# Rebalancing of the expert-gather schedule: more chunks in the early stage, more value chunks on the Vector engine, and top-k ranges tied to the early count

A Trainium2 kernel in raw Bass, reviewed for correctness before it was run.

## The reference

~~~python
import jax, jax.numpy as jnp
from jax import lax
import numpy as np
import math
D_MODEL = 1024
BATCH = 1
SEQ = 512
DEPTH = 1
N_META = 16
POOL_WIDTH = D_MODEL // 2
POOL_WINDOWS = (2, 4, 8, 16)
POOL_GROUP = POOL_WIDTH // len(POOL_WINDOWS)
N_HEADS = 8
HEAD_DIM = 64
ATTN_WIDTH = N_HEADS * HEAD_DIM
Q_BLOCK = 128
RMS_EPS = 1e-6
IN_SIZES = (POOL_WIDTH, POOL_WIDTH, ATTN_WIDTH, ATTN_WIDTH, ATTN_WIDTH, ATTN_WIDTH, N_HEADS, D_MODEL, D_MODEL)
N_IN = 2 * POOL_WIDTH + 4 * ATTN_WIDTH + N_HEADS + 2 * D_MODEL
def _split_points():
    pts, acc = [], 0
    for s in IN_SIZES[:-1]:
        acc += s
        pts.append(acc)
    return pts
def rmsnorm(x, g):
    xf = x.astype(jnp.float32)
    xf = xf * lax.rsqrt(jnp.mean(xf * xf, axis=-1, keepdims=True) + RMS_EPS)
    return (xf * g.astype(jnp.float32)).astype(x.dtype)
def causal_multiscale_pool(u, pool_w, pool_scale):
    B, L, _ = u.shape
    groups = jnp.split(u, len(POOL_WINDOWS), axis=-1)
    pos = jnp.arange(L, dtype=jnp.float32)[:, None]
    pooled = []
    for w, ug in zip(POOL_WINDOWS, groups):
        uf = ug.astype(jnp.float32)
        c = jnp.cumsum(uf, axis=1)
        c_prev = jnp.pad(c, ((0, 0), (w, 0), (0, 0)))[:, :L]
        count = jnp.minimum(pos + 1.0, float(w))
        pooled.append((c - c_prev) / count - uf)
    p = jnp.stack(pooled, axis=2).astype(u.dtype)
    y = jnp.einsum('blgc,gcd->blgd', p, pool_w)
    return y.reshape(B, L, POOL_WIDTH) * pool_scale
def forgetting_attention(q, k, v, log_f):
    B, L, H, Dh = q.shape
    pad = (Q_BLOCK - L % Q_BLOCK) % Q_BLOCK
    padw = ((0, 0), (pad, 0), (0, 0), (0, 0))
    qp, kp, vp = jnp.pad(q, padw), jnp.pad(k, padw), jnp.pad(v, padw)
    c = jnp.cumsum(log_f, axis=1)
    c = jnp.transpose(jnp.pad(c, ((0, 0), (pad, 0), (0, 0))), (0, 2, 1))
    Lp = L + pad
    scale = 1.0 / np.sqrt(HEAD_DIM)
    outs = []
    for i in range(Lp // Q_BLOCK):
        q0, q1 = i * Q_BLOCK, (i + 1) * Q_BLOCK
        qb, kb, vb = qp[:, q0:q1], kp[:, :q1], vp[:, :q1]
        s = jnp.einsum('bqhd,bkhd->bhqk', qb, kb).astype(jnp.float32) * scale
        s = s + c[:, :, q0:q1, None] - c[:, :, None, :q1]
        q_idx = jnp.arange(q0, q1)[:, None]
        k_idx = jnp.arange(q1)[None, :]
        valid = (k_idx <= q_idx) & ((k_idx >= pad) | (k_idx == q_idx))
        s = jnp.where(valid, s, -jnp.inf)
        p = jax.nn.softmax(s, axis=-1)
        outs.append(jnp.einsum('bhqk,bkhd->bqhd', p.astype(vb.dtype), vb))
    o = jnp.concatenate(outs, axis=1)[:, pad:]
    return o
def hybrid_layer(x, norm_g, w_in, b_forget, pool_w, pool_scale, w_up_pool, w_up_attn, w_out):
    B, L, _ = x.shape
    h = rmsnorm(x, norm_g)
    proj = jnp.einsum('bld,dn->bln', h, w_in)
    u_pool, z_pool, q, k, v, z_attn, f_logit, g_pool, g_attn = jnp.split(proj, _split_points(), axis=-1)
    y_pool = causal_multiscale_pool(u_pool, pool_w, pool_scale) * jax.nn.silu(z_pool)
    q = q.reshape(B, L, N_HEADS, HEAD_DIM)
    k = k.reshape(B, L, N_HEADS, HEAD_DIM)
    v = v.reshape(B, L, N_HEADS, HEAD_DIM)
    log_f = jax.nn.log_sigmoid((f_logit + b_forget).astype(jnp.float32))
    y_attn = forgetting_attention(q, k, v, log_f).reshape(B, L, ATTN_WIDTH) * jax.nn.silu(z_attn)
    merged = (jax.nn.sigmoid(g_pool) * jnp.einsum('blc,cd->bld', y_pool, w_up_pool)
              + jax.nn.sigmoid(g_attn) * jnp.einsum('blc,cd->bld', y_attn, w_up_attn))
    return x + jnp.einsum('bld,de->ble', merged, w_out)
def first_inputs(seed: int = 0) -> dict:
    key = jax.random.key(seed)
    ks = jax.random.split(key, 12)
    f0 = sum(IN_SIZES[:6])
    x = jax.random.normal(ks[0], (BATCH, SEQ, D_MODEL), jnp.float32)
    meta_tokens = jax.random.normal(ks[1], (N_META, D_MODEL), jnp.float32)
    norm_g = 1.0 + 0.02 * jax.random.normal(ks[2], (DEPTH, D_MODEL), jnp.float32)
    w_in = jax.random.normal(ks[3], (DEPTH, D_MODEL, N_IN), jnp.float32) * D_MODEL ** -0.5
    w_in = w_in.at[:, :, f0:f0 + N_HEADS].multiply(0.1)
    b_forget = (jnp.linspace(1.0, 6.0, N_HEADS, dtype=jnp.float32)[None, :]
                + 0.1 * jax.random.normal(ks[4], (DEPTH, N_HEADS), jnp.float32))
    pool_w = jax.random.normal(ks[5], (DEPTH, len(POOL_WINDOWS), POOL_GROUP, POOL_GROUP), jnp.float32) * POOL_GROUP ** -0.5
    pool_scale = 1.0 + 0.1 * jax.random.normal(ks[6], (DEPTH, POOL_WIDTH), jnp.float32)
    w_up_pool = jax.random.normal(ks[7], (DEPTH, POOL_WIDTH, D_MODEL), jnp.float32) * POOL_WIDTH ** -0.5
    w_up_attn = jax.random.normal(ks[8], (DEPTH, ATTN_WIDTH, D_MODEL), jnp.float32) * ATTN_WIDTH ** -0.5
    w_out = jax.random.normal(ks[9], (DEPTH, D_MODEL, D_MODEL), jnp.float32) * D_MODEL ** -0.5
    final_norm_g = 1.0 + 0.02 * jax.random.normal(ks[10], (D_MODEL,), jnp.float32)
    return {"x": x, "meta_tokens": meta_tokens, "norm_g": norm_g, "w_in": w_in,
            "b_forget": b_forget, "pool_w": pool_w, "pool_scale": pool_scale,
            "w_up_pool": w_up_pool, "w_up_attn": w_up_attn, "w_out": w_out,
            "final_norm_g": final_norm_g}
def first_block(x, meta_tokens, norm_g, w_in, b_forget, pool_w, pool_scale, w_up_pool, w_up_attn, w_out, final_norm_g):
    B = x.shape[0]
    meta = jnp.broadcast_to(meta_tokens.astype(x.dtype)[None], (B, N_META, D_MODEL))
    h = jnp.concatenate([meta, x], axis=1)
    for l in range(DEPTH):
        h = hybrid_layer(h, norm_g[l], w_in[l], b_forget[l], pool_w[l], pool_scale[l],
                         w_up_pool[l], w_up_attn[l], w_out[l])
    h = rmsnorm(h, final_norm_g)
    return h[:, N_META:]
CHUNK = 64
TOKEN_BLOCK = 128
EPS = 1e-6
SB_HEADS = 8
SB_HEAD_DIM = 64
SB_WIDTH = SB_HEADS * SB_HEAD_DIM
MLA_HEADS = 8
MLA_NOPE_DIM = 64
MLA_ROPE_DIM = 32
MLA_QK_DIM = MLA_NOPE_DIM + MLA_ROPE_DIM
MLA_V_DIM = 64
MLA_Q_RANK = 384
MLA_KV_RANK = 256
MLA_WIDTH = MLA_HEADS * MLA_V_DIM
ROPE_THETA = 10000.0
MIX_WIDTH = SB_WIDTH + MLA_WIDTH
IN_SPLITS = (SB_WIDTH, 2 * SB_WIDTH, 3 * SB_WIDTH,
             3 * SB_WIDTH + MLA_Q_RANK,
             3 * SB_WIDTH + MLA_Q_RANK + MLA_KV_RANK)
IN_PROJ_WIDTH = 3 * SB_WIDTH + MLA_Q_RANK + MLA_KV_RANK + MLA_ROPE_DIM
PEER_HEADS = 8
PEER_N_KEYS = 128
PEER_N_EXPERTS = PEER_N_KEYS * PEER_N_KEYS
PEER_KEY_DIM = 256
PEER_HALF_DIM = PEER_KEY_DIM // 2
PEER_TOPK = 16
def rms_norm(x, g):
    xf = x.astype(jnp.float32)
    y = xf * lax.rsqrt(jnp.mean(xf * xf, axis=-1, keepdims=True) + EPS)
    return (y * g.astype(jnp.float32)).astype(x.dtype)
def rope(x, pos):
    r = x.shape[-1]
    half = r // 2
    inv_freq = 1.0 / (ROPE_THETA ** (jnp.arange(half, dtype=jnp.float32) * (2.0 / r)))
    ang = pos.astype(jnp.float32)[..., None] * inv_freq
    cos = jnp.cos(ang)[:, :, None, :]
    sin = jnp.sin(ang)[:, :, None, :]
    xf = x.astype(jnp.float32)
    x1, x2 = xf[..., :half], xf[..., half:]
    out = jnp.concatenate([x1 * cos - x2 * sin, x1 * sin + x2 * cos], axis=-1)
    return out.astype(x.dtype)
def to_query_blocks(q):
    b, s, h, d = q.shape
    return q.reshape(b, s // Q_BLOCK, Q_BLOCK, h, d).transpose(1, 0, 3, 2, 4)
def from_query_blocks(o):
    nb, b, qb, h, d = o.shape
    return o.transpose(1, 0, 2, 3, 4).reshape(b, nb * qb, h * d)
def stick_breaking_attention(q, k, v):
    b, s, h, d = q.shape
    nb = s // Q_BLOCK
    scale = d ** -0.5
    kpos = jnp.arange(s)
    def block(args):
        qi, bi = args
        z = jnp.einsum('bhqd,bshd->bhqs', qi, k,
                       preferred_element_type=jnp.float32) * scale
        qpos = bi * Q_BLOCK + jnp.arange(Q_BLOCK)
        strict = kpos[None, :] < qpos[:, None]
        log_fail = jnp.where(strict, jax.nn.log_sigmoid(-z), 0.0)
        later = lax.cumsum(log_fail, axis=3, reverse=True) - log_fail
        a = jnp.where(strict, jnp.exp(jax.nn.log_sigmoid(z) + later), 0.0)
        return jnp.einsum('bhqs,bshd->bqhd', a.astype(v.dtype), v)
    out = lax.map(block, (to_query_blocks(q), jnp.arange(nb)))
    return from_query_blocks(out)
def chunk_causal_softmax_attention(q, k, v):
    b, s, h, dq = q.shape
    nb = s // Q_BLOCK
    scale = dq ** -0.5
    kchunk = jnp.arange(s) // CHUNK
    def block(args):
        qi, bi = args
        sc = jnp.einsum('bhqd,bshd->bhqs', qi, k,
                        preferred_element_type=jnp.float32) * scale
        qchunk = (bi * Q_BLOCK + jnp.arange(Q_BLOCK)) // CHUNK
        allowed = kchunk[None, :] <= qchunk[:, None]
        p = jax.nn.softmax(jnp.where(allowed, sc, -jnp.inf), axis=-1)
        return jnp.einsum('bhqs,bshd->bqhd', p.astype(v.dtype), v)
    out = lax.map(block, (to_query_blocks(q), jnp.arange(nb)))
    return from_query_blocks(out)
def peer_ffn(h, w_q, sub_keys, u, v):
    b, s, d = h.shape
    nb = (b * s) // TOKEN_BLOCK
    k = PEER_TOPK
    def block(xt):
        q = (xt @ w_q).reshape(TOKEN_BLOCK, PEER_HEADS, 2, PEER_HALF_DIM)
        sc = jnp.einsum('thcd,chnd->thcn', q, sub_keys,
                        preferred_element_type=jnp.float32)
        top_s, top_i = lax.top_k(sc, k)
        cand_s = top_s[:, :, 0, :, None] + top_s[:, :, 1, None, :]
        cand_i = top_i[:, :, 0, :, None] * PEER_N_KEYS + top_i[:, :, 1, None, :]
        best_s, best_pos = lax.top_k(cand_s.reshape(TOKEN_BLOCK, PEER_HEADS, k * k), k)
        idx = jnp.take_along_axis(cand_i.reshape(TOKEN_BLOCK, PEER_HEADS, k * k),
                                  best_pos, axis=-1)
        g = jax.nn.softmax(best_s, axis=-1)
        pre = jnp.einsum('td,thkd->thk', xt, u[idx], preferred_element_type=jnp.float32)
        coef = (g * jax.nn.gelu(pre, approximate=False)).astype(v.dtype)
        return jnp.einsum('thk,thkd->td', coef, v[idx])
    out = lax.map(block, h.reshape(nb, TOKEN_BLOCK, d))
    return out.reshape(b, s, d)
def second_inputs(seed: int = 0) -> dict:
    key = jax.random.key(seed)
    ks = jax.random.split(key, 20)
    f32 = jnp.float32
    def w(k_, shape, fan_in):
        return jax.random.normal(k_, shape, f32) * (fan_in ** -0.5)
    def gain(k_, shape):
        return 1.0 + 0.02 * jax.random.normal(k_, shape, f32)
    x = jax.random.normal(ks[0], (BATCH, SEQ, D_MODEL), f32)
    offset = jax.random.randint(ks[1], (BATCH, 1), 0, 1024, dtype=jnp.int32)
    positions = (offset + jnp.arange(SEQ, dtype=jnp.int32)[None, :]).astype(jnp.int32)
    return {
        "x": x,
        "positions": positions,
        "attn_norm": gain(ks[2], (DEPTH, D_MODEL)),
        "w_in": w(ks[3], (DEPTH, D_MODEL, IN_PROJ_WIDTH), D_MODEL),
        "cq_norm": gain(ks[4], (DEPTH, MLA_Q_RANK)),
        "w_uq": w(ks[5], (DEPTH, MLA_Q_RANK, MLA_HEADS * MLA_QK_DIM), MLA_Q_RANK),
        "ckv_norm": gain(ks[6], (DEPTH, MLA_KV_RANK)),
        "w_ukv": w(ks[7], (DEPTH, MLA_KV_RANK, MLA_HEADS * (MLA_NOPE_DIM + MLA_V_DIM)), MLA_KV_RANK),
        "q_norm": gain(ks[8], (DEPTH, MLA_QK_DIM)),
        "k_norm": gain(ks[9], (DEPTH, MLA_QK_DIM)),
        "sb_out_norm": gain(ks[10], (DEPTH, SB_WIDTH)),
        "mla_out_norm": gain(ks[11], (DEPTH, MLA_WIDTH)),
        "w_o": w(ks[12], (DEPTH, MIX_WIDTH, D_MODEL), MIX_WIDTH),
        "ffn_norm": gain(ks[13], (DEPTH, D_MODEL)),
        "peer_w_q": w(ks[14], (DEPTH, D_MODEL, PEER_HEADS * PEER_KEY_DIM), D_MODEL),
        "peer_sub_keys": w(ks[15], (DEPTH, 2, PEER_HEADS, PEER_N_KEYS, PEER_HALF_DIM), PEER_HALF_DIM),
        "peer_u": w(ks[16], (DEPTH, PEER_N_EXPERTS, D_MODEL), D_MODEL),
        "peer_v": w(ks[17], (DEPTH, PEER_N_EXPERTS, D_MODEL), D_MODEL),
    }
def second_block(x, positions, attn_norm, w_in, cq_norm, w_uq, ckv_norm, w_ukv, q_norm, k_norm,
              sb_out_norm, mla_out_norm, w_o, ffn_norm, peer_w_q, peer_sub_keys, peer_u, peer_v):
    b, s, _ = x.shape
    for l in range(DEPTH):
        h = rms_norm(x, attn_norm[l])
        proj = h @ w_in[l]
        sb_q, sb_k, sb_v, cq, ckv, k_pe = jnp.split(proj, IN_SPLITS, axis=-1)
        sb = stick_breaking_attention(sb_q.reshape(b, s, SB_HEADS, SB_HEAD_DIM),
                                      sb_k.reshape(b, s, SB_HEADS, SB_HEAD_DIM),
                                      sb_v.reshape(b, s, SB_HEADS, SB_HEAD_DIM))
        q = (rms_norm(cq, cq_norm[l]) @ w_uq[l]).reshape(b, s, MLA_HEADS, MLA_QK_DIM)
        kv = (rms_norm(ckv, ckv_norm[l]) @ w_ukv[l]).reshape(b, s, MLA_HEADS, MLA_NOPE_DIM + MLA_V_DIM)
        k_nope, v = kv[..., :MLA_NOPE_DIM], kv[..., MLA_NOPE_DIM:]
        k_rot = jnp.broadcast_to(k_pe[:, :, None, :], (b, s, MLA_HEADS, MLA_ROPE_DIM))
        k = jnp.concatenate([k_nope, k_rot], axis=-1)
        q = rms_norm(q, q_norm[l])
        k = rms_norm(k, k_norm[l])
        q = jnp.concatenate([q[..., :MLA_NOPE_DIM], rope(q[..., MLA_NOPE_DIM:], positions)], axis=-1)
        k = jnp.concatenate([k[..., :MLA_NOPE_DIM], rope(k[..., MLA_NOPE_DIM:], positions)], axis=-1)
        mla = chunk_causal_softmax_attention(q, k, v)
        mixed = jnp.concatenate([rms_norm(sb, sb_out_norm[l]),
                                 rms_norm(mla, mla_out_norm[l])], axis=-1)
        x = x + mixed @ w_o[l]
        x = x + peer_ffn(rms_norm(x, ffn_norm[l]), peer_w_q[l], peer_sub_keys[l],
                         peer_u[l], peer_v[l])
    return x
def setup_inputs(seed=0):
    out = dict(first_inputs(seed))
    for name, value in second_inputs(seed + 1).items():
        if name != "x":
            out[name + "_2"] = value
    return out
def reference(
    x, meta_tokens, norm_g, w_in, b_forget, pool_w, pool_scale, w_up_pool, w_up_attn, w_out,
    final_norm_g, positions_2, attn_norm_2, w_in_2, cq_norm_2, w_uq_2, ckv_norm_2, w_ukv_2,
    q_norm_2, k_norm_2, sb_out_norm_2, mla_out_norm_2, w_o_2, ffn_norm_2, peer_w_q_2,
    peer_sub_keys_2, peer_u_2, peer_v_2,
):
    x = first_block(
        x, meta_tokens, norm_g, w_in, b_forget, pool_w, pool_scale, w_up_pool, w_up_attn, w_out,
        final_norm_g,
    )
    return second_block(
        x, positions_2, attn_norm_2, w_in_2, cq_norm_2, w_uq_2, ckv_norm_2, w_ukv_2, q_norm_2,
        k_norm_2, sb_out_norm_2, mla_out_norm_2, w_o_2, ffn_norm_2, peer_w_q_2, peer_sub_keys_2,
        peer_u_2, peer_v_2,
    )
_drawn_inputs = setup_inputs
def setup_inputs(seed=0):
    import zlib
    import numpy as np
    out = dict(_drawn_inputs(seed))
    spreads = {}
    factors = {'norm_g': 5.179,
     'attn_norm_2': 2.85,
     'cq_norm_2': 5.763,
     'ckv_norm_2': 3.749,
     'q_norm_2': 5.486,
     'k_norm_2': 6.265,
     'sb_out_norm_2': 5.436,
     'mla_out_norm_2': 5.411,
     'ffn_norm_2': 8.0,
     'peer_w_q_2': 5.318,
     'peer_sub_keys_2': 5.292,
     'peer_u_2': 5.856,
     'peer_v_2': 5.298}
    for name, (base, spread) in spreads.items():
        noise = np.random.default_rng([zlib.crc32(name.encode()), seed]).standard_normal(out[name].shape)
        drawn = base * np.exp(spread * noise) if base else spread * noise
        out[name] = __import__('jax').numpy.asarray(drawn.astype(out[name].dtype))
    for name, factor in factors.items():
        out[name] = (out[name] * factor).astype(out[name].dtype)
    return out
~~~

## The kernel before

This version passed the check below.

Parts that the change does not touch are left out, as marked.

~~~python
from contextlib import ExitStack
from itertools import chain
import numpy as np
import concourse.bass as bass
from concourse import mybir
ALU = mybir.AluOpType
ACT = mybir.ActivationFunctionType
F32 = mybir.dt.float32
BF16 = mybir.dt.bfloat16
U32 = mybir.dt.uint32
I32 = mybir.dt.int32
U16 = mybir.dt.uint16
AX = mybir.AxisListType.X
P = 128
D = 1024
T = 512
NT = T // P
META = 16
L = META + T
KC = D // P
H = 8
HD = 64
CH = T // P
EPS = 1e-6
NEG = -1e30
BELOW = -3e38
CQ, CKV, ROPE = 384, 256, 32
LAT = CQ + CKV + ROPE
QK = 96
NK = 128
TOPK = 16
INV_FREQ = 1.0 / (np.float32(10000.0) ** (np.arange(ROPE // 2, dtype=np.float32) * np.float32(2.0 / ROPE)))
TWO_PI = 2 * np.pi
TP1 = 6.28125
TP2 = float(np.float32(np.round((TWO_PI - TP1) * 2**21) / 2**21))
TP3 = float(np.float32(TWO_PI - TP1 - TP2))
MAGIC = 1.5 * 2**23
G = 2
TG = NT // G
W = TG * P
LG = META + W
SLOTS = 5
SW = 2048
UNITS = 129
EARLY_BUFS = 6
DENSE_CHUNKS = TG * 8
EARLY_CHUNKS = 18
LAG = 2
EDGE = TOPK // 2
SUMS = TOPK + (TOPK - 1) * EDGE
HALF = NK // 2
PICK = 8
BUILDS = TG * P // PICK
def build(nc, a, out):
    ctx = ExitStack()
    with ctx:
        def sb(name, shape, dt=F32):
            return ctx.enter_context(nc.sbuf_tensor("sb_" + name, shape, dt))
        def sem(name):
            return ctx.enter_context(nc.semaphore(name))
        ident = sb("ident", [P, P])
        identb = sb("identb", [P, P], BF16)
        masks = sb("masks", [P, 3, P], BF16)
        ones = sb("ones", [P, 1])
        eps = sb("eps", [P, 1])
        eye8 = sb("eye8", [H, H])
        gains = sb("gains", [P, 64])
        gain_row = sb("gain_row", [P, D])
        qk_gain = sb("qk_gain", [P, 2, QK])
        stat = sb("stat", [P, 128])
        rstat = sb("rstat", [P, TG, 2, 2 * H])
        newton = sb("newton", [P, 2, 2 * H])
        pstat = sb("pstat", [P, 2, NT * H])
        negc = sb("negc", [H, L])
        freq = sb("freq", [P, ROPE // 2])
        trig = sb("trig", [P, 2, NT, ROPE // 2])
        angle = sb("angle", [P, 2, NT * ROPE // 2])
        posi = sb("posi", [P, NT], I32)
        posf = sb("posf", [P, NT])
        iota = sb("iota", [P, NK])
        utail = sb("utail", [P, CH, META])
        poolw = sb("poolw", [P, CH, P])
        f_w = sb("f_w", [P, KC, H])
        idx = sb("idx", [P, NT, H * TOPK], U32)
        soft = sb("soft", [P, NT, H * TOPK])
        coef = sb("coef", [P, NT, H * TOPK])
        wring = sb("wring", [P, SLOTS, SW])
        AW = nc.sbuf_bytes_remaining // 4
        arena = sb("arena", [P, AW])
        psum = ctx.enter_context(nc.psum_tensor("ps", [P, 8, 512], F32))
        def cut(at, *shape):
            n = int(np.prod(shape))
            assert at + n <= AW, (at, n, AW)
            v = arena[:, at:at + n]
            if len(shape) == 2:
                v = v.rearrange("p (a b) -> p a b", a=shape[0])
            elif len(shape) == 3:
                v = v.rearrange("p (a b c) -> p a b c", a=shape[0], b=shape[1])
            return v
        at = 0
        x1 = cut(at, TG, D); at += TG * D
        xn = cut(at, TG, D); at += TG * D
        keys_at = at
        sk, mk, sv, mv, mk_at = [], [], [], [], []
        for g in range(G):
            sk.append(cut(at, CH, W)); at += CH * W
            mk_at.append(at)
            mk.append(cut(at, H, W)); at += H * W
            sv.append(cut(at, TG, T)); at += TG * T
            mv.append(cut(at, TG, T)); at += TG * T
        first_at = keys_at + (at - keys_at) // 2
        kT = cut(first_at, CH, L)
        vtok = cut(first_at + CH * L, NT, T)
        vmeta = cut(first_at + CH * L + NT * T, T)
        assert CH * L + NT * T + T <= at - first_at
        skT_at = at
        skT = cut(at, 2 * H, P); at += 2 * H * P
        sc = cut(at, 2 * H, P); at += 2 * H * P
        spare2 = cut(at, 2, P)
        cand2 = cut(at, 2, SUMS); at += 2 * SUMS
        cand = cut(at, 2, SUMS)
        onehot = cut(at, 2 * TOPK, TOPK)
        at += 2 * TOPK * TOPK
        tops = cut(at, 4, TOPK); at += 4 * TOPK
        best = cut(at, 2, TOPK); at += 2 * TOPK
        topif = angle[:, 0, :].rearrange("p (a b) -> p a b", a=4)
        posf2 = angle[:, 1, :].rearrange("p (a b) -> p a b", a=2)
        digits = cut(at, 2, 2, TOPK); at += 4 * TOPK
        topi = cut(at, 2 * TOPK).bitcast(U16); at += 2 * TOPK
        posn = cut(at, TOPK).bitcast(U16); at += TOPK
        posab = cut(at, 2 * TOPK).bitcast(U16); at += 2 * TOPK
        tb = at
        hT = cut(tb, KC, LG)
        qT = cut(tb + KC * LG, CH, W)
        za = cut(tb + KC * LG + CH * W, CH, W)
        zp = cut(tb + KC * LG + 2 * CH * W, CH, W)
        gates_at = tb + KC * LG + 3 * CH * W
        gate = cut(gates_at, 2, KC, W)
        Pb = cut(gates_at + 2 * KC * W, 2, L)
        PT = cut(gates_at + 2 * KC * W + 2 * L, 2, 5, P)
        layer_end = gates_at + 2 * KC * W + 2 * L + 10 * P
        xs = cut(tb + KC * LG, TG, D)
        junk = cut(gates_at + 2 * KC * W, D)
        uT = cut(gates_at, CH, LG)
        win = cut(gates_at + CH * LG, 2, LG)
        lf = cut(gates_at + CH * LG + 2 * LG, 3, LG)
        xmeta = cut(gates_at + 3 * D, D)
        assert CH * LG + 5 * LG <= 3 * D
        x2T = cut(tb, KC, W)
        og = cut(tb, 2 * CH, W)
        sq = cut(tb + KC * W, CH, W)
        mq = cut(tb + KC * W + CH * W, H, W)
# ... lines 153 to 182 left out
        KEYS = range(len(gathered), len(gathered) + 2 * (first_at - keys_at) // D)
        gathered += [cut(keys_at + n * D, D) for n in range(len(KEYS))]
        RING = range(len(gathered), len(gathered) + (SLOTS - 1) * SW // D)
# ... lines 186 to 188 left out
        SCORES = range(len(gathered), len(gathered) + SW // D)
        gathered += [wring[:, last_scores, e * D:(e + 1) * D] for e in range(SW // D)]
        OVER = range(len(gathered), len(gathered) + (HALF * TG * P) // D - TG - 1)
        gathered += [cut(tb + (TG + 1 + n) * D, D) for n in range(len(OVER))]
        NB = len(gathered)
# ... lines 194 to 255 left out
        GATES = [(s, c) for s in range(2) for c in range(KC // 2)]
# ... lines 257 to 305 left out
                    ring(f"{name}{g}{c}", "A")
            for t in range(TG):
                for j in range(2):
                    for e in range(2):
                        ring(f"qkT{g}{t}{j}{e}", "A")
            if g == 0:
                for j in range(4):
                    ring(f"skT{j}", "A")
            dense_a[g] = sum(b == "A" for _, b in plan)
            dense_v[g] = sum(b == "V" for _, b in plan)
        PREP = [("xT", 0), ("xT", 1), ("q", 0), ("q", 1), ("s", 0), ("q", 2), ("s", 1), ("q", 3), ("s", 2), ("s", 3)]
        NP = len(PREP)
        PROJECT_AT = {2: (0, 1), 3: (2, 3)}
        PREP_AT = {5: (0, 1, 2), 6: (3, 4, 5), 7: (6, 7, 8)}
        w_in = a["w_in"][0]
        w_in2 = a["w_in_2"][0]
        def chunks(w):
            return w.rearrange("(c p) n -> p c n", p=P)
        U, Z, Q, K, V, ZA, F, G0, G1 = 0, 512, 1024, 1536, 2048, 2560, 3072, 3080, 4104
        units, where = [], {}
        def weight(name, src, step, free):
            where[name] = []
            for k in range(0, src.shape[1], step):
                hi = min(k + step, src.shape[1])
                where[name].append((len(units), k, hi))
                units.append((src[:, k:hi, :], free))
        def dense(tag):
            return dense_done, index[tag] + 1
        for g in range(G):
            for name, c0, tag in (("zp", Z, f"zp{g}1"), ("u", U, f"u{g}1" if g else "u03"),
                                  ("k", K, f"k{g}1" if g else "k03"), ("q", Q, f"q{g}1"),
                                  ("v", V, "vm" if g == 0 else f"v{g}1"), ("za", ZA, f"za{g}1")):
                weight(f"{name}{g}", chunks(w_in[:, c0:c0 + 512]), 4, dense(tag))
            for s, g0 in enumerate((G0, G1)):
                for j in range(2):
                    weight(f"g{g}{s}{j}", chunks(w_in[:, g0 + 512 * j:g0 + 512 * j + 512]), 4,
                           dense(f"g{g}{s}{2 * j + 1}"))
            weight(f"wup0{g}", chunks(a["w_up_pool"][0]), 2, dense(f"up1{g}3"))
            weight(f"wup1{g}", chunks(a["w_up_attn"][0]), 2, dense(f"up1{g}3"))
            weight(f"wout{g}", chunks(a["w_out"][0]), 2, dense(f"y{g}11"))
            weight(f"cqkv{g}", chunks(w_in2[:, 1536:2208]), 3, dense(f"ckv{g}1"))
            weight(f"sq{g}", chunks(w_in2[:, 0:512]), 4, dense(f"sq{g}1"))
            weight(f"uq{g}", chunks(a["w_uq_2"][0]), 2, dense(f"uq{g}11"))
            weight(f"ukv{g}", chunks(a["w_ukv_2"][0]), 2, dense(f"ukv{g}11"))
            weight(f"sk{g}", chunks(w_in2[:, 512:1024]), 4, dense(f"sk{g}1"))
            weight(f"sv{g}", chunks(w_in2[:, 1024:1536]), 4, dense(f"sv{g}1"))
            if g == 0:
                weight("subk", a["peer_sub_keys_2"][0].rearrange("c h n d -> n (c h) d"), 16, dense("skT3"))
            for t in range(TG * g, TG * g + TG):
                for kind in range(2):
                    weight(f"wo{kind}{t}", chunks(a["w_o_2"][0][512 * kind:512 * kind + 512]), 2,
                           (wo_done, 4 * t + 3 + kind))
                for j in range(4):
                    weight(f"pq{j}{t}", chunks(a["peer_w_q_2"][0][:, 512 * j:512 * j + 512]), 4,
                           (prep_mm, NP * t + PREP.index(("q", j)) + 1))
        assert len(units) == UNITS
        def slot(n):
            src = units[n][0]
            c, w = src.shape[1], src.shape[2]
            return wring[:, n % SLOTS, 0:c * w].rearrange("p (c w) -> p c w", c=c)
        def wk(name, k):
            n, k0 = [(n, k0) for n, k0, hi in where[name] if k0 <= k < hi][0]
            return slot(n)[:, k - k0, :]
        def wait_weight(pe, name, k):
            for n, k0, _ in where[name]:
                if k == k0:
                    pe.wait_ge(w_landed[n % SLOTS], 16 * (n // SLOTS + 1))
        ATT = [(i, h) for i in range(NT) for h in range(H)]
        NA = TG * H
        def wo_bank(i, n):
            return (7, 4, 5, 6)[n] if i % TG == TG - 1 else 7
        def scores_of(t):
            if t % TG == 0:
                return sc
            if t < TG:
                return x1.rearrange("p a b -> p (a b)").rearrange("p (a b) -> p a b", b=P)
            return wring[:, last_scores, :].rearrange("p (a b) -> p a b", b=P)
        def sums_of(t):
            b = (0, 2, 6, 4)[t]
            return psum[:, b:b + 2, :]
        def prep_ps(t, n):
            return psum[:, (0, 2, 1, 3)[n % 4] if t % TG == TG - 1 else 7, :]
        def meta_ps(n, i):
            if i < NT - 1:
                return psum[0:META, 4 + n % 2, 3 * P:4 * P]
            return psum[0:META, 2 * (n % 2) + 1, P:2 * P]
        CHUNKS = NT * H
        def head(kind, k, rows=range(TOPK)):
            return [(kind, k, j) for j in rows]
        V_FIRST, U_FIRST = DENSE_CHUNKS, (EARLY_CHUNKS + 1, EARLY_CHUNKS + 2)
        SHARED, V_SECOND = 18, 17
        U_SECOND = EARLY_CHUNKS + 9, EARLY_CHUNKS + 10
        BY_VECTOR = head("u", U_SECOND[0]) + head("v", SHARED, range(1, TOPK, 2)) + head("u", U_SECOND[1])
        BY_TENSOR = head("v", V_SECOND) + head("v", SHARED, range(0, TOPK, 2))
        def beside_first(b):
            return [("u", U_FIRST[b // TOPK], b % TOPK)] + ([("v", V_FIRST, b // 2)] if b % 2 else [])
        def vector_rows(b):
            return 2 if b % 4 == 3 else 1
        def tensor_rows(b):
            return 0 if b % 4 == 3 else 1
        def beside_second(b):
            v0 = sum(vector_rows(m) for m in range(b))
            t0 = sum(tensor_rows(m) for m in range(b))
            return BY_VECTOR[v0:v0 + vector_rows(b)] + BY_TENSOR[t0:t0 + tensor_rows(b)]
        WITH_TILES = range(EARLY_CHUNKS + 3, EARLY_CHUNKS + 9)
        ALL_VECTOR = range(SHARED + 1, SHARED + 1 + 2)
        LATER = [("u", k) for k in range(EARLY_CHUNKS + 11, CHUNKS)] + [("v", k) for k in ALL_VECTOR]
        LAST = range(ALL_VECTOR[-1] + 1, CHUNKS)
        order_of_dmas = [row for k in range(EARLY_CHUNKS) for row in head("u", k)]
        order_of_dmas += [("d", i, 0) for i in range(NK)] + head("u", EARLY_CHUNKS)
        order_of_dmas += [row for b in range(BUILDS) for row in beside_first(b)]
        order_of_dmas += [row for k in WITH_TILES for row in head("u", k)]
        order_of_dmas += [row for b in range(BUILDS) for row in beside_second(b)]
        order_of_dmas += [row for kind, k in LATER for row in head(kind, k)]
        order_of_dmas += [row for k in LAST for row in head("v", k)]
        place = {row: n for n, row in enumerate(order_of_dmas)}
        GATHERS = len(order_of_dmas)
        assert GATHERS == len(place) == CHUNKS * TOPK + (CHUNKS - DENSE_CHUNKS) * TOPK + NK
        LATE = EARLY_CHUNKS * TOPK
        ROWS = LATE + NK
        OPEN = place["v", LAST[0], 0]
        def on_vector(k, j):
            return k in ALL_VECTOR or k not in (V_FIRST, V_SECOND) and j % 2 == 1
        v_at, taken = {}, {False: 0, True: 0}
        for k in range(DENSE_CHUNKS, CHUNKS):
            for j in range(TOPK):
                v_at[k, j] = taken[on_vector(k, j)]
                taken[on_vector(k, j)] += 1
        tile_ring = list(RING)[:-2]
        row_ring = list(KEYS) + list(RING)[-2:]
        opening = list(KEYS) + list(range(4)) + list(RING)[-2:]
        turned = (OPEN - ROWS - len(opening)) % len(row_ring)
        last_ring = row_ring[turned:] + row_ring[:turned] + list(SCORES) + list(OVER) + tile_ring
        def buf(n):
            if n < LATE:
                return n % EARLY_BUFS
            if n < ROWS:
                return tile_ring[(n - LATE) % len(tile_ring)]
            if n < ROWS + len(opening):
                return opening[n - ROWS]
            if n < OPEN:
                return row_ring[(n - ROWS - len(opening)) % len(row_ring)]
            return last_ring[(n - OPEN) % len(last_ring)]
        uses, count_of, had, seen = {}, {}, {}, {}
        for n in range(GATHERS):
            b = buf(n)
            had[n] = seen.get(b)
            way = b, order_of_dmas[n][0] == "d"
            uses[way] = uses.get(way, 0) + 1
            count_of[n] = 16 * uses[way]
            seen[b] = n
        def wait_buffer(eng, n):
            b = buf(n)
            if had[n] is not None:
                kind, k, j = order_of_dmas[had[n]]
                if kind == "u":
                    eng.wait_ge(u_used, TOPK * k + j + 1)
                elif kind == "d":
                    eng.wait_ge(d_used, k + 1)
                else:
                    eng.wait_ge(vector_used if on_vector(k, j) else v_used, v_at[k, j] + 1)
            elif b in KEYS:
                eng.wait_ge(s2_done[0], NA * G)
                eng.wait_ge(s2_done[1], NA * G)
                eng.wait_ge(pv2_done, NA * G)
            elif b in RING:
                eng.wait_ge(prep_mm, NP * NT)
            elif b in SCORES:
                eng.wait_ge(prep_mm, NP * NT)
                eng.wait_ge(top_done, CHUNKS)
            elif b in OVER:
                eng.wait_ge(d_used, NK)
        block = ctx.enter_context(nc.Block())
        @block.sync
        def _(sp):
            for n, (src, _) in enumerate(units):
                if n >= SLOTS:
                    sp.wait_ge(*units[n - SLOTS][1])
                if n == 2:
                    sp.wait_ge(x_in, 16 * (TG + 1))
                sp.dma_start(slot(n), src).then_inc(w_landed[n % SLOTS], 16)
            table = a["peer_v_2"][0]
            for n in range(LATE, ROWS):
                i = n - LATE
                wait_buffer(sp, n)
                sp.dma_start(gathered[buf(n)], table[i * P:(i + 1) * P, :]).then_inc(tile_landed[buf(n)], 16)
            sp.wait_ge(x2_sent, 16 * TG)
            sp.wait_ge(d_used, NK)
            for t in range(TG):
                sp.dma_start(x2r[:, t, :], out[0, t * P:(t + 1) * P, :]).then_inc(x2_back, 16)
            for t in range(NT):
                sp.wait_ge(acc_read, t + 1)
                sp.dma_start(out[0, t * P:(t + 1) * P, :], ostage[:]).then_inc(out_sent, 16)
            sp.wait_ge(out_sent, 16 * NT)
        @block.gpsimd
        def _(gp):
            count = [0]
            def link(ins):
                count[0] += 1
                ins.then_inc(pool_chain, 1)
                gp.wait_ge(pool_chain, count[0])
            nc.gpsimd.memset(ones[:], 1.0)
            nc.gpsimd.memset(eps[:], EPS)
            nc.gpsimd.memset(eye8[:], 0.0)
            nc.gpsimd.memset(masks[:], 0.0)
            for j in range(ROPE // 2):
                nc.gpsimd.memset(freq[:, j:j + 1], float(INV_FREQ[j]))
            nc.gpsimd.memset(identb[:], 0.0)
            link(nc.gpsimd.memset(ident[:], 0.0))
            for m in (ident, identb):
                nc.gpsimd.affine_select(out=m[:], in_=m[:], compare_op=ALU.not_equal, fill=1.0, base=0,
# ... lines 517 to 556 left out
        SMALL = 16 * 13
        @block.scalar
        def _(act):
# ... lines 560 to 911 left out
            nc.scalar.copy(rank_t[:, 2 * TG:3 * TG, :], psum[:, 5, 0:TG * P].rearrange("p (a b) -> p a b", b=P))\
                .then_inc(rank_copied, 1)
            for k in range(V_FIRST, EARLY_CHUNKS):
                exp_soft(k)
            gelu(V_FIRST, EARLY_CHUNKS)
            act.wait_ge(rank_copied, 2)
            beside = diagonals(V_FIRST)
            scaled(0)
            for b in range(BUILDS):
# ... lines 921 to 924 left out
                spread(b)
            for k in range(EARLY_CHUNKS, WITH_TILES[-1]):
                exp_soft(k)
                gelu(k, k + 1)
            beside = chain(diagonals(V_SECOND), diagonals(SHARED))
            scaled(BUILDS)
            for b in range(BUILDS):
# ... lines 932 to 935 left out
                spread(BUILDS + b)
            for k in range(WITH_TILES[-1], CHUNKS - 1):
                exp_soft(k)
                gelu(k, k + 1)
            for k in LAST:
                if k == LAST[2]:
                    exp_soft(CHUNKS - 1)
                    gelu(CHUNKS - 1, CHUNKS)
                for _ in diagonals(k):
                    pass
        @block.vector
        def _(dve):
# ... lines 948 to 1030 left out
                block_, column_ = [posf2[:, n, :].rearrange("p (h r) -> p h r", h=2) for n in range(2)]
                nc.vector.tensor_scalar(digits[:, :, 0, :], block_, 1.0, 0.0, ALU.subtract, ALU.max)
                link(nc.vector.scalar_tensor_tensor(digits[:, :, 1, :], block_, 1.0, block_, ALU.is_equal, ALU.mult))
                link(nc.vector.scalar_tensor_tensor(digits[:, :, 1, :], digits[:, :, 1, :], float(EDGE), column_, ALU.mult,
                                                    ALU.add))
                for h in range(2):
                    link(nc.vector.tensor_tensor(onehot[:], digits[:, h].rearrange("p a r -> p (a r)").unsqueeze(2)
                                                 .to_broadcast([P, 2 * TOPK, TOPK]),
                                                 iota[:, 0:TOPK].unsqueeze(1).to_broadcast([P, 2 * TOPK, TOPK]),
                                                 ALU.is_equal))
                    hot = onehot.rearrange("p (a r) b -> p a r b", a=2)
                    link(nc.vector.tensor_tensor(hot, hot, topif[:, 2 * h:2 * h + 2, :].unsqueeze(2)
                                                 .to_broadcast([P, 2, TOPK, TOPK]), ALU.mult))
                    yield
                    link(nc.vector.tensor_reduce(digits[:, h].rearrange("p a r -> p (a r)"), onehot[:], AX, ALU.add))
                link(nc.vector.scalar_tensor_tensor(digits[:, :, 0, :], digits[:, :, 0, :], float(NK), digits[:, :, 1, :],
                                                    ALU.mult, ALU.add))
                nc.vector.tensor_copy(idx[:, t, 2 * j * TOPK:(2 * j + 2) * TOPK].rearrange("p (h r) -> p h r", h=2),
                                      digits[:, :, 0, :]).then_inc(idx_ready, 2)
                topped[0] += 2
                yield
            def dots(k):
                t, c = divmod(k, H)
                for j in range(TOPK):
                    n = place["u", k, j]
                    s = c * TOPK + j
                    dve.wait_ge(landed[buf(n)], count_of[n])
                    nc.vector.tensor_tensor_reduce(out=gathered[buf(n)], in0=gathered[buf(n)],
                                                   in1=xn[:, t % TG, :], scale=1.0, scalar=0.0, op0=ALU.mult,
                                                   op1=ALU.add, accum_out=coef[:, t, s:s + 1]).then_inc(u_used, 1)
                    yield
            def weigh(k):
                t, c = divmod(k, H)
                cols = slice(c * TOPK, (c + 1) * TOPK)
                dve.wait_ge(soft_exp, k + 1)
                link(nc.vector.reciprocal(pstat[:, 1, k:k + 1], pstat[:, 0, k:k + 1]))
                dve.wait_ge(gelu_done, k + 1)
                nc.vector.scalar_tensor_tensor(coef[:, t, cols], coef[:, t, cols], pstat[:, 1, k:k + 1],
                                               soft[:, t, cols], ALU.mult, ALU.mult).then_inc(coef_done, 1)
            def rows_of_tile(t):
                return x2r[:, t, :] if t < TG else x1[:, t % TG, :]
            def added(k):
                t, c = divmod(k, H)
                for j in range(TOPK):
                    if not on_vector(k, j):
                        continue
                    n = place["v", k, j]
                    s = c * TOPK + j
                    dve.wait_ge(coef_done, k + 1)
                    dve.wait_ge(landed[buf(n)], count_of[n])
                    if v_at[k, j]:
                        dve.wait_ge(vector_used, v_at[k, j])
                    nc.vector.scalar_tensor_tensor(rows_of_tile(t), gathered[buf(n)], coef[:, t, s:s + 1],
                                                   rows_of_tile(t), ALU.mult, ALU.add).then_inc(vector_used, 1)
                    yield
            def finish(t):
                if t < TG:
                    dve.wait_ge(d_used, NK)
                    dve.wait_ge(x2_back, 16 * TG)
                else:
                    dve.wait_ge(v_used, sum(not on_vector(k, j) for k in range(DENSE_CHUNKS, H * t + H)
                                            for j in range(TOPK)))
                mine = sum(on_vector(k, j) for k in range(DENSE_CHUNKS, H * t + H) for j in range(TOPK))
                if t >= TG:
                    dve.wait_ge(vector_used, mine)
                if t:
                    dve.wait_ge(out_sent, 16 * t)
                rows_of = rows_of_tile(t)
                nc.vector.tensor_tensor(ostage[:], rows_of, sums_of(t).rearrange("p a b -> p (a b)"),
                                        ALU.add).then_inc(acc_read, 1)
            def experts():
                def tops_of(*ks):
                    for k in ks[::2]:
                        while k % H + 1 >= routed[k // H]:
                            yield
                        yield from prep_pair(k // 2)
                yield from tops_of(*range(H))
                yield from dots(0)
                for k in range(1, 1 + H // 2):
                    yield from tops_of(H + 2 * k - 2, H + 2 * k - 1)
                    yield from dots(k)
                for k in range(1 + H // 2, 2 * H):
                    yield from dots(k)
                for k in range(DENSE_CHUNKS, EARLY_CHUNKS, 2):
                    yield from tops_of(k, k + 1)
                    yield from dots(k)
                    yield from dots(k + 1)
                split()
                early_over[0] = True
                yield from tops_of(EARLY_CHUNKS, EARLY_CHUNKS + 1)
                while not dense_over[0]:
                    yield
                first_rows = dots(EARLY_CHUNKS)
                for _ in range(len(KEYS) + 4):
                    next(first_rows)
                yield from tops_of(EARLY_CHUNKS + 2, EARLY_CHUNKS + 3)
                for _ in first_rows:
                    pass
                beside = chain(*[dots(k) for k in U_FIRST])
                for b in range(BUILDS):
                    picks(b)
                    if b == 1:
                        for k in range(V_FIRST, EARLY_CHUNKS):
                            weigh(k)
                    next(beside)
                pieces = tops_of(*range(EARLY_CHUNKS + 4, 30))
                for k in WITH_TILES:
                    for j, _ in enumerate(dots(k)):
                        next(pieces, None)
                        if k == WITH_TILES[0] and j < 8:
                            next(pieces, None)
                        yield
                    weigh(k - LAG - 1)
                for _ in pieces:
                    yield
                beside = chain(dots(U_SECOND[0]), added(SHARED), dots(U_SECOND[1]))
                for b in range(BUILDS):
                    picks(BUILDS + b)
                    for _ in range(vector_rows(b)):
                        next(beside)
                for _ in beside:
                    pass
                pieces = tops_of(*range(30, CHUNKS))
                k_w = WITH_TILES[-1] - LAG
                for kind, k in LATER:
                    if kind == "u":
                        for _ in dots(k):
                            next(pieces, None)
                            yield
                        while k_w <= k - LAG:
                            weigh(k_w)
                            k_w += 1
                    else:
                        yield from added(k)
                for _ in pieces:
                    yield
                weigh(CHUNKS - 2)
                for k in LAST:
                    yield from added(k)
                    if k == LAST[2]:
                        weigh(CHUNKS - 1)
                    if k in (25, 26, 27):
                        finish(k - 25)
                finish(NT - 1)
            def split():
                dve.wait_ge(u_used, LATE)
                dve.wait_ge(idx_ready, EARLY_CHUNKS)
                both = idx[:, 0:TG, :].rearrange("p a b -> p (a b)")
                nc.vector.tensor_scalar(rank_u[:, 0, :], both, 7, None, ALU.logical_shift_right)
                link(nc.vector.tensor_scalar(rank_u[:, 1, :], both, NK - 1, None, ALU.bitwise_and))
                nc.vector.tensor_copy(rank[:], rank_u[:]).then_inc(rank_ready, 1)
            def picks(b):
                half, q = divmod(b, BUILDS)
                t, at_ = divmod(q * PICK, P)
                if b < 2:
                    dve.wait_ge(rank_copied, 2)
                else:
                    dve.wait_ge(pick_used, b - 1)
                first_, second_ = [rank_t[:, n * TG + t, at_:at_ + PICK].unsqueeze(2) for n in range(2)]
                nc.vector.tensor_tensor(pick_a[:, b % 2], first_.to_broadcast([P, PICK, HALF]),
                                        iota[:, HALF * half:HALF * (half + 1)].unsqueeze(1)
                                        .to_broadcast([P, PICK, HALF]), ALU.is_equal).then_inc(pick_ones, 1)
                nc.vector.tensor_tensor(pick_j[b % 2], second_.to_broadcast([P, PICK, NK]),
                                        iota[:].unsqueeze(1).to_broadcast([P, PICK, NK]), ALU.is_equal)\
                    .then_inc(pick_done, 1)
            stream = experts()
            def side(n):
                for _ in range(n):
                    next(stream, None)
            def first_norm(g):
                dve.wait_ge(x_in, 16 * (TG + 1) if g == 0 else 16 * (2 * TG + 1))
                dve.wait_ge(norm_rms, 1 if g == 0 else 3)
                refine(stat[:, 8 + TG * g:8 + TG * g + TG], stat[:, TG * g:TG * g + TG])
                for t in range(TG):
                    nc.vector.tensor_scalar(xs[:, t, :], xs[:, t, :], stat[:, 8 + TG * g + t:9 + TG * g + t], None,
                                            ALU.mult).then_inc(xn_done, 1)
                if g == 0:
                    dve.wait_ge(norm_rms, 2)
                    refine(stat[0:META, 12:13], stat[0:META, 4:5])
                    nc.vector.tensor_scalar(xmeta[0:META, :], xmeta[0:META, :], stat[0:META, 12:13], None, ALU.mult)\
                        .then_inc(xn_done, 1)
            def first_dense(g):
                dve.wait_ge(gain_in, 16)
                for c in (1, 3):
                    wait_group(dve, f"hT{g}{c}")
                    freed(nc.vector.tensor_tensor(hT[:, 2 * c:2 * c + 2, META:LG],
                                                  bank(f"hT{g}{c}").rearrange("p (a b) -> p a b", a=2),
                                                  gains[:, GN + 2 * c:GN + 2 * c + 2].unsqueeze(2)
                                                  .to_broadcast([P, 2, W]), ALU.mult), f"hT{g}{c}")
                if g == 0:
                    wait_group(dve, "hTm")
                    freed(nc.vector.tensor_tensor(hT[:, :, 0:META],
                                                  bank("hTm")[:, 0:P].rearrange("p (c m) -> p c m", c=KC),
                                                  gains[:, GN:GN + KC].unsqueeze(2).to_broadcast([P, KC, META]),
                                                  ALU.mult), "hTm")
                for c in range(2):
                    side(13 if g else 3)
                    dve.wait_ge(tanh_done, 4 * g + c + 1)
                    z = zp[:, 2 * c:2 * c + 2, :].rearrange("p a b -> p (a b)")
                    freed(nc.vector.scalar_tensor_tensor(z, z, 1.0, bank(f"zp{g}{c}"), ALU.add, ALU.mult), f"zp{g}{c}")
                side(10 if g else 20)
                if g:
                    nc.vector.tensor_copy(uT[:, :, 0:META], utail[:]).then_inc(pooled, 1)
                dve.wait_ge(small_in, SMALL)
                wait_group(dve, f"f{g}")
                lo = META if g else 0
                freed(nc.vector.tensor_scalar(lf[0:H, 0, lo:LG], bank(f"f{g}")[0:H, 0:LG - lo], gains[0:H, 40:41], None,
                                              ALU.add), f"f{g}")
                wait_evac(dve, f"f{g}")
                dve.sem_inc(decay_x, 1)
                wait_evac(dve, f"u{g}1" if g else "u03")
                if g == 0:
                    link(nc.vector.tensor_copy(utail[:], uT[:, :, W:LG]))
                    dve.sem_inc(pooled, 1)
                dve.wait_ge(pooled, (CH + 1) * g + 1)
                for c in range(CH):
                    src, left = uT[:, c, :], 0
                    for s in range(c + 1):
                        step = 1 << s
                        dst = win[:, s % 2, :]
                        left += step
                        link(nc.vector.tensor_tensor(dst[:, left:LG], src[:, left:LG], src[:, left - step:LG - step],
                                                     ALU.add))
                        src = dst
                    link(nc.vector.scalar_tensor_tensor(uT[:, c, META:LG], src[:, META:LG], 1.0 / (2 << c),
                                                        uT[:, c, META:LG], ALU.mult, ALU.subtract))
                    dve.sem_inc(pooled, 1)
                    side(3)
# ... lines 1259 to 1550 left out
        def _(pe):
# ... lines 1552 to 2013 left out
            for i in range(HALF):
                dense(i)
            beside = chain(weighted(V_SECOND), weighted(SHARED))
            for b in range(BUILDS):
                build(BUILDS + b)
# ... lines 2019 to 2027 left out
def kernel(**inputs):
# ... lines 2029 to 2034 left out
    for name, value in inputs.items():
        v = _np.ascontiguousarray(value)
        arrays[f"in_{name}"] = v
        aps[name] = nc.dram_tensor(f"in_{name}", v.shape, _mybir.dt.from_np(v.dtype), kind="ExternalInput").ap()
    out = nc.dram_tensor("out_0", (1, T, D), F32, kind="ExternalOutput").ap()
# ... lines 2040 to 2042 left out
~~~

## The change

The change takes two more chunks of `u` dot products (18 and 19) into the stage that runs beside the dense layers, so fewer remain after the value-table tiles. The tile and build stages then work on chunks two places later, and only chunk 31 is left as a late `u` chunk. One more value chunk (21) goes wholly to the Vector engine to rebalance the tail. The top-k ranges that held a literal 30 become relative to `EARLY_CHUNKS`.

~~~diff
--- before.py
+++ after.py
@@ -43,9 +43,9 @@
 SW = 2048
 UNITS = 129
 EARLY_BUFS = 6
 DENSE_CHUNKS = TG * 8
-EARLY_CHUNKS = 18
+EARLY_CHUNKS = 20
 LAG = 2
 EDGE = TOPK // 2
 SUMS = TOPK + (TOPK - 1) * EDGE
 HALF = NK // 2
@@ -407,9 +407,9 @@
             v0 = sum(vector_rows(m) for m in range(b))
             t0 = sum(tensor_rows(m) for m in range(b))
             return BY_VECTOR[v0:v0 + vector_rows(b)] + BY_TENSOR[t0:t0 + tensor_rows(b)]
         WITH_TILES = range(EARLY_CHUNKS + 3, EARLY_CHUNKS + 9)
-        ALL_VECTOR = range(SHARED + 1, SHARED + 1 + 2)
+        ALL_VECTOR = range(SHARED + 1, SHARED + 1 + 3)
         LATER = [("u", k) for k in range(EARLY_CHUNKS + 11, CHUNKS)] + [("v", k) for k in ALL_VECTOR]
         LAST = range(ALL_VECTOR[-1] + 1, CHUNKS)
         order_of_dmas = [row for k in range(EARLY_CHUNKS) for row in head("u", k)]
         order_of_dmas += [("d", i, 0) for i in range(NK)] + head("u", EARLY_CHUNKS)
@@ -1132,9 +1132,9 @@
                     if b == 1:
                         for k in range(V_FIRST, EARLY_CHUNKS):
                             weigh(k)
                     next(beside)
-                pieces = tops_of(*range(EARLY_CHUNKS + 4, 30))
+                pieces = tops_of(*range(EARLY_CHUNKS + 4, EARLY_CHUNKS + 12))
                 for k in WITH_TILES:
                     for j, _ in enumerate(dots(k)):
                         next(pieces, None)
                         if k == WITH_TILES[0] and j < 8:
@@ -1149,9 +1149,9 @@
                     for _ in range(vector_rows(b)):
                         next(beside)
                 for _ in beside:
                     pass
-                pieces = tops_of(*range(30, CHUNKS))
+                pieces = tops_of(*range(EARLY_CHUNKS + 12, CHUNKS))
                 k_w = WITH_TILES[-1] - LAG
                 for kind, k in LATER:
                     if kind == "u":
                         for _ in dots(k):
~~~

## The check

The check is the build for the chip, then a run in the instruction-level simulator with its race detector on. The run must end, and the outputs must be finite and agree with the reference within bounds. The ways it can end:

A. it passes
B. a data race: two accesses to the same memory (SBUF, PSUM or DRAM) that nothing orders, a PSUM bank conflict among them
C. a semaphore race: a wait that different increments can meet, or an increment or clear that is not ordered with a wait and can change what the wait sees
D. deadlock or hang: instructions wait on each other for ever, whether the build finds the cycle, the simulator stops, or the run times out
E. NaN or inf turns up in an output or on the way
F. wrong values: finite, but they differ from the reference by more than the check allows
G. a read of memory that was never written or still holds another tile's data, or an access out of bounds
H. the build refuses the kernel: no space, an operand or instruction that the hardware rules do not allow, or a check of the builder such as low-precision accumulation
I. the chip stops the program with an error

## The review, before the run

**Coverage of the gather list.**
- With `EARLY_CHUNKS = 20`, `u` runs 0..19 early, 20 opening, 21 and 22 (`U_FIRST`), 23..28 (`WITH_TILES`), 29 and 30 (`U_SECOND`), and 31 (`LATER`).
- `v` runs 16, 17 and 18, then 19..21 (`ALL_VECTOR`), then 22..31 (`LAST`).
- Each row appears once, giving 512 + 256 + 128 = 896, so the `GATHERS` assertion holds.

**Buffer reuse.**
- `LATE` becomes 320, `ROWS` 448 and `OPEN` 736.
- `opening` is 10 + 4 + 2 = 16 buffers, exactly chunk 20. `row_ring` has 12.
- `turned` is (736-448-16) % 12 = 8. The last row before `OPEN` uses index 271 % 12 = 7, so the rotation continues properly.
- 320 % 6 is 2, so early buffers 0 and 1 are last used by rows 318 and 319, and buffers 2 and 3 by rows 314 and 315. `had`, `count_of` and `wait_buffer` are derived from the list, so each reuse waits for its true previous consumer.
- `u_used` thresholds need dots in ascending chunk order. The stream emits 16..19, 20, 21, 22, 23..28, 29, 30, 31, which is ascending.

**Indices before gathers.**
- `split` waits `idx_ready` for 20, which is reached after pair (18,19), and `u_used` for 320, reached after `dots(19)`.
- Pairs (20,21) and (22,23) precede `dots(21)`, `dots(22)` and `dots(23)`.
- `pieces` now covers 24..31, four pairs as before (22..29). Pair (24,25) must be emitted during `dots(23)`, which gives 16 + 8 = 24 steps. This is the earlier allowance for (22,23) before `dots(22)`.
- The remaining pairs drain before the second builds, so 29, 30 and 31 have indices. The later range `EARLY_CHUNKS + 12..CHUNKS` is empty, and `next(pieces, None)` tolerates that.

**Coefficients.**
- `weigh` covers 16..19 at `b == 1`, then `k - LAG - 1` gives 20..25. `k_w` starts at 26, and after `dots(31)` it runs 26..29. Then come 30, and 31 at `LAST[2]` = 24. There is no gap or repeat, so `coef_done` stays in step.
- ScalarE does exp and gelu for 16..19, 20..27, 28..30 and 31. Chunk 27 needs only `dots(27)`, before the second builds. `weigh(28)` and `weigh(29)` come after all `picks(BUILDS + b)` are issued, so ScalarE can reach their gelus.
- Gelu 31 needs `dots(31)`, which precedes every late `v` row. No cycle appears.
- `gelu(V_FIRST, EARLY_CHUNKS)` grows from 32 to 64 columns, still inside tile 2.

**Value rows.**
- `on_vector` drives `v_at`, the waits and `finish`. VectorE consumes 18 odd, 19..21 whole, then odd rows from 22. TensorE consumes 16, 17, 18 even, then even rows from 22. Both match ascending `v_at`.
- Coefficients 19..21 are ready before `LATER`.
- Tile 3's first TensorE row is still chunk 24, and tile 2's last still lies in chunk 23, so the PSUM group edges do not move.
- `finish(0..2)` at chunks 25..27 and `finish(3)` remain inside or after `LAST`. By `finish(2)` all tile 2 vector rows have been issued.

**Last ring.** It has 33 buffers. `SCORES` waits `top_done` for 32, `OVER` waits `d_used` for 128, and the tile ring waits its last `d` use. ScalarE issues diagonals 22 and 23 before gelu 31, so buffers can free before `weigh(31)`.

**Numerics and bounds.** Only the accumulation path of chunk 21 moves from PSUM to an fp32 VectorE add. Rounding is the only difference.

**Least trusted place.** The main dense code's use of `early_over` and the `side(...)` budgets is left out. `split` now comes 32 dot steps and one top-k pair later, and `tops_of(18, 19)` needs `routed[2]` of at least 4 where 2 was enough.

If the omitted code spins on `early_over` before the second score group, the build never ends. If TensorE waits for `rank_ready` ahead of work that VectorE waits for first, the run deadlocks. The visible ScalarE order puts the end of the rank copies directly before the builds. `tops_of` also yields until its scores are routed. The ScalarE order argues against the second hang.

Chances: A 0.80, B 0.04, C 0.02, D 0.09, E 0.01, F 0.02, G 0.01, H 0.01, I 0.00.

Forecast: A.

## The result

The version passed the check. It also gave the right result on a Trainium2 chip.

## An earlier try

An earlier version of this change deadlocked:

~~~text
DeadlockException: Deadlock detected!
simulate(): machine quiescent with 29 timeline(s) still parked — deadlock:
  core 0 I-10064: parked on SemWait { wait: SyncWait { sync_type: semaphore, id: 188, ant_name: Some("gathered9"), wait_mode: sem_ge_imm, wait_value: Some(272), wait_reg: None }, receive_overhead_ns: 7 }
  core 0 I-10066: parked on DeviceAcquire { device: Engine { engine: DVE, component: WAIT_STAGE }, role: OTHER, parts: DeviceParts { mask: 65535, mode: 0 } }
  core 0 I-10067: parked on DeviceAcquire { device: Engine { engine: DVE, component: WAIT_STAGE }, role: OTHER, parts: DeviceParts { mask: 65535, mode: 0 } }
  core 0 I-10069: parked on DeviceAcquire { device: Engine { engine: DVE, component: WAIT_STAGE }, role: OTHER, parts: DeviceParts { mask: 65535, mode: 0 } }
  core 0 I-10071: parked on DeviceAcquire { device: Engine { engine: DVE, component: WAIT_STAGE }, role: OTHER, parts: DeviceParts { mask: 65535, mode: 0 } }
  core 0 I-10072: parked on DeviceAcquire { device: Engine { engine: DVE, component: WAIT_STAGE }, role: OTHER, parts: DeviceParts { mask: 65535, mode: 0 } }
[cut]
~~~

From that version to this one:

~~~diff
--- before.py
+++ after.py
@@ -1127,36 +1127,36 @@
                 for _ in first_rows:
                     pass
                 beside = chain(*[dots(k) for k in U_FIRST])
                 for b in range(BUILDS):
                     picks(b)
                     if b == 1:
                         for k in range(V_FIRST, EARLY_CHUNKS):
                             weigh(k)
                     next(beside)
-                pieces = tops_of(*range(EARLY_CHUNKS + 4, 30))
+                pieces = tops_of(*range(EARLY_CHUNKS + 4, EARLY_CHUNKS + 12))
                 for k in WITH_TILES:
                     for j, _ in enumerate(dots(k)):
                         next(pieces, None)
                         if k == WITH_TILES[0] and j < 8:
                             next(pieces, None)
                         yield
                     weigh(k - LAG - 1)
                 for _ in pieces:
                     yield
                 beside = chain(dots(U_SECOND[0]), added(SHARED), dots(U_SECOND[1]))
                 for b in range(BUILDS):
                     picks(BUILDS + b)
                     for _ in range(vector_rows(b)):
                         next(beside)
                 for _ in beside:
                     pass
-                pieces = tops_of(*range(30, CHUNKS))
+                pieces = tops_of(*range(EARLY_CHUNKS + 12, CHUNKS))
                 k_w = WITH_TILES[-1] - LAG
                 for kind, k in LATER:
                     if kind == "u":
                         for _ in dots(k):
                             next(pieces, None)
                             yield
                         while k_w <= k - LAG:
                             weigh(k_w)
                             k_w += 1
~~~

## Which parts matter

Each of these was run through the same check:

- the change without its part at lines 47 to 47 (from `EARLY_CHUNKS = 18`) of the kernel before: passed the check
- the change without its part at lines 411 to 411 (from `ALL_VECTOR = range(SHARED + 1, SHARED + 1 + 2)`) of the kernel before: passed the check
- the change without its part at lines 1136 to 1136 (from `pieces = tops_of(*range(EARLY_CHUNKS + 4, 30))`) of the kernel before: deadlocked ("DeadlockException: Deadlock detected! / simulate(): machine quiescent with 29 timeline(s) still parked — deadlock: /   core 0 I-10064: parked on SemWait { wait: SyncWait { sync_type: semaphore, id: 188, ant_name: Some("gathered9"), wait_mode: sem_ge_imm, wait_value: Some(272), wait_reg: None }, receive_overhead_ns: 7 }")

## Why

**What decides it: the top-k ranges.** A gather of chunk `k` needs the indices that `prep_pair(k // 2)` writes, announced by `.then_inc(idx_ready, 2)`. VectorE issues that pair itself and later waits for the gathered rows in `dots(k)`. The pair must therefore precede `dots(k)` in VectorE's own stream.

Before the change, `tops_of(*range(EARLY_CHUNKS + 4, 30))` covered 22..29 and `U_SECOND` was chunks 27 and 28. Pair (30,31) followed in the next range, stepped beside `dots(29)`, so the literal 30 was enough. With `EARLY_CHUNKS = 20`, `U_SECOND` is 29 and 30. The changed line covers 24..31, and `for _ in pieces:` drains it before the second builds.

**The earlier try.** It kept 30 in both ranges. In code order, the waiter comes first: `dots(U_SECOND[1])`, pulled by `next(beside)` in the second build loop, waits with `dve.wait_ge(landed[buf(n)], count_of[n])`. The holder comes below it: `tops_of(*range(30, CHUNKS))`, which would have written the indices of chunk 30. VectorE waits for a row whose gather depends on an instruction later in VectorE's own stream.

The message fits by count.
- `beside_second` starts at row 608. The vector rows are 16 of `u` 29, then 8 of `v` 18, then `u` 30.
- Vector row 24 falls at `b = 19`, as row 647.
- Its ring place is (647-448-16) % 12 = 3, the fourth `KEYS` buffer. That is buffer 9 if `KEYS` begins at 6, which the early `n % EARLY_BUFS` suggests but left-out lines would settle.
- That buffer is filled once in `opening` and 16 times by the ring up to row 647, so the count is 17 × 16 = 272. The tool shows "gathered9" and `wait_value: Some(272)`.

**The ablations agree.** Without the part at line 1136, the same instruction parks on the same value. There the second range is empty, so pair (30,31) never appears, but VectorE stops before that difference matters. Without the line 47 part, both new ranges give 22..29 and 30..31 again, and that version passes. Without the line 411 part it also passes, so the third whole chunk on VectorE is not needed for correctness. Keeping 30 only in the second range was not run; by the code it would issue pair (30,31) twice.

**Buffers.** `had`, `count_of`, `uses` and `turned` are computed from `order_of_dmas`, so moving `LATE` to 320 and `OPEN` to 736 moves the waits with it. `wait_buffer` asks for the consumer of the last row in that buffer.

**Softmax weights.** `weigh` runs 16..19, then 20..25 from `k - LAG - 1`, then 26..29, then 30 and 31. That ascending order keeps `dve.wait_ge(coef_done, k + 1)` meaningful. ScalarE's ranges use `EARLY_CHUNKS` and `WITH_TILES[-1]`, so they moved by the same two. A literal there could have left one engine waiting for a chunk the other had not reached (not run).

**Value rows.** `on_vector` decides which engine's count a row enters, both in `v_at` and in the sums in `finish`, so taking chunk 21 whole changes those waits together.

**Not settled.** The GpSimd wait on `idx_ready`, `early_over` and `dense_over` in the dense code, and the TensorE loops stand in left-out lines. That the gather waits on `idx_ready` is inferred from its name and from the deadlock.

## On a chip

This version also gave the right result on a Trainium2 chip, though the record says nothing of repeated runs or timing. DMA completion is one thing to check by reading: the Trainium skill's "DMA: Bandwidth & Descriptors" says that two DMAs in flight on one semaphore can meet a count early. Here the printed tile loads refill a buffer after `wait_buffer` has seen its last consumer, and `landed` and `tile_landed` are indexed by buffer. The loop that issues the row gathers is left out.

## The review in hindsight

The forecast was right. The deciding step was "The remaining pairs drain before the second builds, so 29, 30 and 31 have indices." The earlier try and the run without line 1136 show that this condition is the one the change stands on.

The review stated it, correctly, in one sentence. It did not say that the old literal 30 would have left `dots(30)` waiting for a pair issued below it. It named `early_over` and the `side(...)` budgets as the least trusted place instead, and nothing in the runs points there. The printed code could have ranked the two: `U_SECOND = EARLY_CHUNKS + 9, EARLY_CHUNKS + 10` against the literal 30 gives chunk 30 with no indices.

One small inaccuracy: "the accumulation path of chunk 21 moves from PSUM to an fp32 VectorE add" holds for the even rows only. `on_vector` already gave the odd rows of chunk 21 to VectorE.

## What to carry to other kernels

When a schedule constant moves, list every range that still ends in a literal and recompute which items each stage consumes and which it has produced by then. If one engine both prepares the indices for a gather and later waits for the gathered rows, check in that engine's own program order that the preparation comes first. A wait value in a deadlock message can be counted back to a row of the DMA list, which tells which row is missing. Whether its producer is late or absent must be read in the code: here the version that issued pair (30,31) too late and the one that never issued it parked on the same value.
